# Finer PE waits on the split weights, an earlier first S5 C-product, and first-row transposes ahead of the LN1 tail

A Trainium2 kernel in raw Bass, reviewed for correctness before it was run.

## The reference

~~~python
import math
import jax, jax.numpy as jnp
from jax import lax
import numpy as np
D_MODEL = 2048
BATCH = 1
SEQ = 256
DEPTH = 1
GRID_W = 64
NA_HEADS = 8
NA_HEAD_DIM = 128
NA_WIDTH = NA_HEADS * NA_HEAD_DIM
NA_MAX_ROWS = 8
NA_COLS = 16
S5_GROUP = 16
S5_GROUPS = 64
S5_WIDTH = S5_GROUP * S5_GROUPS
S5_STATE = 64
D_FF = 256 * (-(-8 * D_MODEL // (3 * 256)))
IN_COLS = 3 * NA_WIDTH + S5_WIDTH + 2 * D_MODEL
LN_EPS = 1e-5
DEEPNORM_ALPHA = (2.0 * DEPTH) ** 0.25
DEEPNORM_BETA = (8.0 * DEPTH) ** -0.25
kernel_name = "hybrid_natten_s5_gated_deepnorm"
def _layer_norm(x, g, b):
    xf = x.astype(jnp.float32)
    mu = jnp.mean(xf, axis=-1, keepdims=True)
    var = jnp.mean(jnp.square(xf - mu), axis=-1, keepdims=True)
    y = (xf - mu) * lax.rsqrt(var + LN_EPS) * g.astype(jnp.float32) + b.astype(jnp.float32)
    return y.astype(x.dtype)
def _neighbourhood_attention(q, k, v, rpb):
    bsz, seq = q.shape[0], q.shape[1]
    rows = seq // GRID_W
    kh = min(NA_MAX_ROWS, rows)
    kw = NA_COLS
    grid = lambda t: t.reshape(bsz, rows, GRID_W, NA_HEADS, NA_HEAD_DIM)
    qg, kg, vg = grid(q), grid(k), grid(v)
    cols = jnp.arange(GRID_W)
    col_start = jnp.clip(cols - kw // 2, 0, GRID_W - kw)
    col_mask = (cols[None, :] >= col_start[:, None]) & (cols[None, :] < col_start[:, None] + kw)
    col_idx = jnp.clip(cols[None, :] - cols[:, None], -(kw - 1), kw - 1) + (NA_COLS - 1)
    rpb32 = rpb.astype(jnp.float32)
    scale = NA_HEAD_DIM ** -0.5
    def row_block(r):
        r0 = jnp.clip(r - kh // 2, 0, rows - kh)
        q_r = lax.dynamic_index_in_dim(qg, r, axis=1, keepdims=False)
        k_b = lax.dynamic_slice_in_dim(kg, r0, kh, axis=1)
        v_b = lax.dynamic_slice_in_dim(vg, r0, kh, axis=1)
        s = jnp.einsum("bqhd,bikhd->bhqik", q_r, k_b).astype(jnp.float32) * scale
        row_idx = r0 + jnp.arange(kh) - r + (NA_MAX_ROWS - 1)
        bias = rpb32[:, row_idx][:, :, col_idx].transpose(0, 2, 1, 3)
        s = jnp.where(col_mask[None, None, :, None, :], s + bias[None], -1e30)
        p = jax.nn.softmax(s.reshape(bsz, NA_HEADS, GRID_W, kh * GRID_W), axis=-1)
        p = p.reshape(s.shape).astype(v.dtype)
        return jnp.einsum("bhqik,bikhd->bqhd", p, v_b)
    out = lax.map(row_block, jnp.arange(rows))
    return out.transpose(1, 0, 2, 3, 4).reshape(bsz, seq, NA_WIDTH)
def _s5_scan(u, a_re, a_im, log_dt, b_re, b_im, c_re, c_im, reverse):
    f32 = jnp.float32
    lam = lax.complex(a_re.astype(f32), a_im.astype(f32))
    dt = jnp.exp(log_dt.astype(f32))[:, None]
    lam_bar = jnp.exp(lam * dt)
    b = lax.complex(b_re.astype(f32), b_im.astype(f32))
    b_bar = ((lam_bar - 1.0) / lam)[..., None] * b
    bu = jnp.einsum("blgc,gpc->blgp", u.astype(jnp.complex64), b_bar)
    a = jnp.broadcast_to(lam_bar, bu.shape)
    def combine(e1, e2):
        a1, s1 = e1
        a2, s2 = e2
        return a1 * a2, a2 * s1 + s2
    _, states = lax.associative_scan(combine, (a, bu), reverse=reverse, axis=1)
    return (jnp.einsum("blgp,gcp->blgc", states.real, c_re.astype(f32))
            - jnp.einsum("blgp,gcp->blgc", states.imag, c_im.astype(f32)))
def setup_inputs(seed: int = 0) -> dict:
    key = jax.random.key(seed)
    ks = jax.random.split(key, 32)
    f32 = jnp.float32
    L = DEPTH
    nrm = lambda k, shape, sc: jax.random.normal(k, shape, f32) * sc
    n = jnp.arange(S5_STATE, dtype=f32)
    return {
        "x": nrm(ks[0], (BATCH, SEQ, D_MODEL), 1.0),
        "w_in": nrm(ks[1], (L, D_MODEL, IN_COLS), D_MODEL ** -0.5),
        "b_gate": nrm(ks[2], (L, 2 * D_MODEL), 0.02),
        "na_rpb": nrm(ks[3], (L, NA_HEADS, 2 * NA_MAX_ROWS - 1, 2 * NA_COLS - 1), 0.1),
        "w_na_out": nrm(ks[4], (L, NA_WIDTH, D_MODEL), NA_WIDTH ** -0.5),
        "s5_a_re": -0.5 + nrm(ks[5], (L, 2, S5_GROUPS, S5_STATE), 0.01),
        "s5_a_im": math.pi * n + nrm(ks[6], (L, 2, S5_GROUPS, S5_STATE), 0.01),
        "s5_log_dt": jax.random.uniform(ks[7], (L, 2, S5_GROUPS), f32, math.log(1e-3), math.log(1e-1)),
        "s5_b_re": nrm(ks[8], (L, 2, S5_GROUPS, S5_STATE, S5_GROUP), (2 * S5_GROUP) ** -0.5),
        "s5_b_im": nrm(ks[9], (L, 2, S5_GROUPS, S5_STATE, S5_GROUP), (2 * S5_GROUP) ** -0.5),
        "s5_c_re": nrm(ks[10], (L, 2, S5_GROUPS, S5_GROUP, S5_STATE), (2 * S5_STATE) ** -0.5),
        "s5_c_im": nrm(ks[11], (L, 2, S5_GROUPS, S5_GROUP, S5_STATE), (2 * S5_STATE) ** -0.5),
        "s5_d": nrm(ks[12], (L, S5_GROUPS, S5_GROUP), 1.0),
        "w_glu": nrm(ks[13], (L, S5_WIDTH, S5_WIDTH), S5_WIDTH ** -0.5),
        "b_glu": nrm(ks[14], (L, S5_WIDTH), 0.02),
        "w_s5_out": nrm(ks[15], (L, S5_WIDTH, D_MODEL), S5_WIDTH ** -0.5),
        "w_out": nrm(ks[16], (L, D_MODEL, D_MODEL), DEEPNORM_BETA * D_MODEL ** -0.5),
        "ln1_g": 1.0 + nrm(ks[17], (L, D_MODEL), 0.02),
        "ln1_b": nrm(ks[18], (L, D_MODEL), 0.02),
        "w_ffn_gate": nrm(ks[19], (L, D_MODEL, D_FF), D_MODEL ** -0.5),
        "w_ffn_up": nrm(ks[20], (L, D_MODEL, D_FF), D_MODEL ** -0.5),
        "w_ffn_down": nrm(ks[21], (L, D_FF, D_MODEL), DEEPNORM_BETA * D_FF ** -0.5),
        "ln2_g": 1.0 + nrm(ks[22], (L, D_MODEL), 0.02),
        "ln2_b": nrm(ks[23], (L, D_MODEL), 0.02),
    }
def reference(x, w_in, b_gate, na_rpb, w_na_out, s5_a_re, s5_a_im, s5_log_dt, s5_b_re, s5_b_im,
              s5_c_re, s5_c_im, s5_d, w_glu, b_glu, w_s5_out, w_out, ln1_g, ln1_b,
              w_ffn_gate, w_ffn_up, w_ffn_down, ln2_g, ln2_b):
    bsz, seq, _ = x.shape
    splits = [NA_WIDTH, 2 * NA_WIDTH, 3 * NA_WIDTH, 3 * NA_WIDTH + S5_WIDTH,
              3 * NA_WIDTH + S5_WIDTH + D_MODEL]
    for l in range(DEPTH):
        proj = x @ w_in[l]
        q, k, v, u, g_att, g_ssm = jnp.split(proj, splits, axis=-1)
        g_att = jax.nn.sigmoid(g_att + b_gate[l, :D_MODEL])
        g_ssm = jax.nn.sigmoid(g_ssm + b_gate[l, D_MODEL:])
        heads = lambda t: t.reshape(bsz, seq, NA_HEADS, NA_HEAD_DIM)
        y_att = _neighbourhood_attention(heads(q), heads(k), heads(v), na_rpb[l]) @ w_na_out[l]
        ug = u.astype(jnp.float32).reshape(bsz, seq, S5_GROUPS, S5_GROUP)
        y_f = _s5_scan(ug, s5_a_re[l, 0], s5_a_im[l, 0], s5_log_dt[l, 0], s5_b_re[l, 0], s5_b_im[l, 0],
                       s5_c_re[l, 0], s5_c_im[l, 0], reverse=False)
        y_b = _s5_scan(ug, s5_a_re[l, 1], s5_a_im[l, 1], s5_log_dt[l, 1], s5_b_re[l, 1], s5_b_im[l, 1],
                       s5_c_re[l, 1], s5_c_im[l, 1], reverse=True)
        y_s = (y_f + y_b + s5_d[l].astype(jnp.float32) * ug).reshape(bsz, seq, S5_WIDTH).astype(x.dtype)
        y_s = jax.nn.gelu(y_s)
        y_s = y_s * jax.nn.sigmoid(y_s @ w_glu[l] + b_glu[l])
        y_ssm = y_s @ w_s5_out[l]
        mix = (g_att * y_att + g_ssm * y_ssm) @ w_out[l]
        h = _layer_norm(DEEPNORM_ALPHA * x + mix, ln1_g[l], ln1_b[l])
        ff = (jax.nn.silu(h @ w_ffn_gate[l]) * (h @ w_ffn_up[l])) @ w_ffn_down[l]
        x = _layer_norm(DEEPNORM_ALPHA * h + ff, ln2_g[l], ln2_b[l])
    return x
_drawn_inputs = setup_inputs
def setup_inputs(seed=0):
    import zlib
    import numpy as np
    out = dict(_drawn_inputs(seed))
    spreads = {}
    factors = {'b_gate': 52.792,
     'na_rpb': 8.0,
     's5_a_re': 64.0,
     's5_a_im': 60.592,
     's5_log_dt': 62.0,
     's5_b_re': 64.0,
     's5_b_im': 64.0,
     's5_c_re': 64.0,
     's5_c_im': 64.0,
     'b_glu': 56.612,
     'ln1_g': 2.712,
     'ln1_b': 2.726,
     'ln2_g': 8.015,
     'ln2_b': 8.153}
    for name, (base, spread) in spreads.items():
        noise = np.random.default_rng([zlib.crc32(name.encode()), seed]).standard_normal(out[name].shape)
        drawn = base * np.exp(spread * noise) if base else spread * noise
        out[name] = __import__('jax').numpy.asarray(drawn.astype(out[name].dtype))
    for name, factor in factors.items():
        out[name] = (out[name] * factor).astype(out[name].dtype)
    return out
~~~

## The kernel before

This version passed the check below.

Parts that the change does not touch are left out, as marked.

~~~python
from contextlib import ExitStack
import numpy as np
import concourse.bass as bass
from concourse import mybir
F32 = mybir.dt.float32
F32R = mybir.dt.float32r
I32 = mybir.dt.int32
ALU = mybir.AluOpType
ACT = mybir.ActivationFunctionType
AX = mybir.AxisListType
P = 128
T = 256
TT = T // P
D = 2048
KD = D // P
HEADS = 8
DH = 128
GRID_W = 64
ROWS = T // GRID_W
NA_ROWS = 8
WIN = 16
NW = HEADS * DH
SW = 1024
KS = SW // P
GROUPS = 64
GC = 16
NS = 64
DFF = 5632
KF = DFF // P
EPS = 1e-5
ALPHA = 2.0 ** 0.25
SCALE = DH ** -0.5
X_TO_W = {0: 0, 3: 1, 5: 2, 7: 3}
LAG_P = 3
LAG = 2
XP = 8
HC = 1024
RAW = 4
SPL = 3
PER_F = 12
TILES = 8
Q = 4
NB = T // Q
AT, BT = 4, 8
BASE = 2 * AT + 2 * BT
O_AC, O_AS, O_BC, O_BS = 0, AT, 2 * AT, 2 * AT + BT
BAND, SHIFT = 160, 96
TOK = np.arange(T).reshape(ROWS, GRID_W).T.reshape(-1)
H_U = 0
H_V = H_U + 2 * KS
H_LOOP = H_V + 2 * KS
H_NA1 = H_LOOP + PER_F * HEADS
H_GLU = H_NA1 + 8
H_NA2 = H_GLU + 8
H_S5O = H_NA2 + 8
H_WO = H_S5O + KD
H_FF = H_WO + 4 * (KD // 2)
H_DN = H_FF + 4 * KF
H_END = H_DN + 4 * (KF // 2)
N_U, N_V, N_LOOP = 0, 8, 12
N_NA1 = N_LOOP + 6 * HEADS
N_GLU, N_NA2, N_S5O = N_NA1 + 8, N_NA1 + 16, N_NA1 + 24
N_WO = N_S5O + KD
N_FF = N_WO + 8
N_DN = N_FF + 2 * KF
U_ORDER = [(0, 0), (1, 0), (2, 0), (0, 1), (1, 1), (2, 1)] + [(n, h) for n in range(3, KS) for h in range(2)]
FF_ORDER = [(0, 0), (1, 0), (2, 0), (3, 0), (0, 1), (1, 1), (2, 1), (3, 1), (4, 0), (4, 1), (5, 0), (5, 1)]
LN2_DVE, LN2_POOL = [0, 1, 2, 4, 5, 6], [3, 7]
LN2_BANKS = (0, 1, 2, 3, 6, 7)
U_EVAC = [i + LAG for i, (_, h) in enumerate(U_ORDER) if h == 1]
EXP_C = [1 / 2, 1 / 6, 1 / 24, 1 / 120, 1 / 720, 1 / 5040]
SIN_C = [-1 / 6, 1 / 120, -1 / 5040, 1 / 362880, -1 / 39916800, 1 / 6227020800]
COS_C = [-1 / 2, 1 / 24, -1 / 720, 1 / 40320, -1 / 3628800, 1 / 479001600]
MAGIC = 12582912.0
LN2_HI, LN2_LO = 0.693359375, -2.12194440e-4
TWO_PI = [6.28125, 0.0019340515136718750, 1.2556659146753e-06]
ROWS_N = tuple((d, j, j if d else Q - 1 - j) for d in range(2) for j in range(Q) if (j if d else Q - 1 - j) > 0)
def build(nc, wstream, xT, xtok, b_rows, b_states, c_rows, params, bias, cols, lnrows, out):
    ctx = ExitStack()
    with ctx:
# ... lines 81 to 83 left out
        def sem(name):
            return ctx.enter_context(nc.semaphore(name))
# ... lines 86 to 127 left out
        S = at("S", [P, TT, T + SHIFT], F32, 214.75)
        PT = at("PT", [P, TT, BAND], F32, 217.5)
# ... lines 130 to 141 left out
        ps = [ctx.enter_context(nc.psum_tensor(f"bank{i}", [P, 512], F32)) for i in range(8)]
        VB, YB, AB, WB = 3, 5, 6, 7
        u_dram = nc.dram_tensor("u_dram", [P, KS, T], F32, kind="Internal").ap()
        lam_dram = nc.dram_tensor("lam_dram", [Q - 1, 2 * KS, 2, 4, 2 * NS], F32, kind="Internal").ap()
        lag_dram = nc.dram_tensor("lag_dram", [P, 7 * 32], F32, kind="Internal").ap()
        v_dram = nc.dram_tensor("v_dram", [T, NW], F32, kind="Internal").ap()
# ... lines 148 to 182 left out
        stat_ready, sqrt_loaded, var_ready, sd_ready, ln_step, norm_ready = (
            sem(n) for n in ("stat_ready", "sqrt_loaded", "var_ready", "sd_ready", "ln_step", "norm_ready"))
        hT_odd, norm_second = sem("hT_odd"), sem("norm_second")
        hT_psum, hT_f32, hT_hi, hT_lo, h_step = (sem(n) for n in ("hT_psum", "hT_f32", "hT_hi", "hT_lo", "h_step"))
# ... lines 187 to 237 left out
        def _(sp):
            def load(m, c):
                if not (isinstance(m, int) and 12 * m + c < RAW):
                    sp.wait_ge(lo_ready, 12 * m + (c - RAW + 1))
                sp.dma_start(raw[:, c % RAW, :], wstream[bass.ds(12 * m + c, 1), :, :].rearrange("o p n -> p (o n)")
# ... lines 243 to 289 left out
            for f in range(HEADS):
                for j in range(PER_F):
# ... lines 292 to 313 left out
                    load(0, H_LOOP + PER_F * f + j)
            for c in range(H_NA1, H_S5O + KD):
                if c == H_S5O:
                    sp.wait_ge(ys_lo, 2)
                if c in (H_S5O, H_S5O + 2, H_S5O + 4, H_S5O + 6):
                    b = slice(256 * (c - H_S5O), 256 * (c - H_S5O) + 512)
                    sp.dma_start(hp[:, :, b], xtok[:, b].rearrange("(t p) n -> p t n", p=P)).then_inc(xtok_landed, 16)
                if c in (H_S5O + 8, H_S5O + 11):
                    n = (c - H_S5O - 8) // 3
                    sp.dma_start(lnrow[:, n, :], lnrows[n:n + 1, :].to_broadcast([P, D])).then_inc(ln1_landed, 16)
                load(0, c)
            for c in range(H_WO, H_FF + 4):
                load(0, c)
            n0 = (H_END - H_FF - 4) // 12
            c0 = H_FF + 4
            with sp.Fori(0, n0 // 2) as m:
                for c in range(c0, c0 + 12):
# ... lines 331 to 340 left out
            for n, i in enumerate(LN2_DVE):
                sp.wait_ge(ln2_dve, n + 1)
                t, b = i // 4, slice(i % 4 * 512, i % 4 * 512 + (256 if i == LN2_DVE[5] else 512))
                sp.dma_start(out[t * P:(t + 1) * P, b], hp[:, t, b]).then_inc(stored, 16)
            t, b = LN2_DVE[5] // 4, slice(LN2_DVE[5] % 4 * 512 + 256, LN2_DVE[5] % 4 * 512 + 512)
            sp.wait_ge(ln2_dve, 7)
            sp.dma_start(out[t * P:(t + 1) * P, b], hp[:, t, b]).then_inc(stored, 16)
            sp.wait_ge(stored, 16 * len(LN2_DVE) + 16)
            sp.wait_ge(pool_stored, 16 * len(LN2_POOL))
        @block.gpsimd
        def _(pool):
            pool.memset(ident[:, :], 0.0).then_inc(const_step, 1)
            pool.memset(eps1[:, :], EPS).then_inc(const_step, 1)
            pool.wait_ge(const_step, 2)
            pool.affine_select(out=ident[:, :], in_=ident[:, :], compare_op=ALU.not_equal, fill=1.0, base=0,
                               pattern=[[-1, P]], channel_multiplier=1).then_inc(const_step, 1)
            pool.memset(lrow[:, :, :, 0, :], 1.0).then_inc(rows_set, 1)
# ... lines 358 to 424 left out
            for n in range(8):
                v, b = hp[:, n // 4, n % 4 * 512:n % 4 * 512 + 512], slice(n % 4 * 512, n % 4 * 512 + 512)
                pool.wait_ge(mid_ready, 2 * n + 2)
                pool.tensor_tensor(v, v, lnrow[:, 0, b], ALU.mult).then_inc(h_step, 1)
# ... lines 429 to 433 left out
            for n, i in enumerate(LN2_POOL):
                v, b = hp[:, i // 4, i % 4 * 512:i % 4 * 512 + 512], slice(i % 4 * 512, i % 4 * 512 + 512)
                pool.wait_ge(ln2_norm, n + 1)
                pool.tensor_tensor(v, v, lnrow[:, 0, b], ALU.mult).then_inc(ln2_mul, 1)
# ... lines 438 to 440 left out
        def _(act):
            def split_hi(m, c):
                act.wait_ge(raw_landed[c % RAW], 48 * m + 16 * (c // RAW + 1))
                if not (isinstance(m, int) and 12 * m + c < SPL):
                    act.wait_ge(w_used, 12 * m + (c - SPL + 1))
                act.activation(whi[:, c % SPL, :], raw[:, c % RAW, :], ACT.Copy).then_inc(hi_ready, 1)
            def store_v(b):
                act.wait_ge(uv_copied, KS + 2 * b + 2)
# ... lines 449 to 459 left out
            def spread_c(f):
# ... lines 461 to 465 left out
                for g in range(2):
                    h = slice(64 * g, 64 * g + 64)
                    act.activation(cp[h, f % 2, :, :, :, 16 * g:16 * g + 16].rearrange("p r t j n -> p (r t) j n"),
                                   cm[h, :, :].rearrange("p i (t j n) -> p (i t) j n", j=Q + 1, n=16), ACT.Copy
                                   ).then_inc(c_spread, 1)
            def decay_row(f):
                if f == 0:
# ... lines 473 to 500 left out
            for i in range(XP):
                act.wait_ge(x_landed[i], 16)
                act.activation(act16[:, 2 * i:2 * i + 2, 0, :], xraw[:, 2 * i:2 * i + 2, :], ACT.Copy).then_inc(x_hi, 1)
                if i < 2:
                    act.wait_ge(raw_landed[0] if i else half_landed, 16)
                    act.activation(whi[:, 0, 512 * i:512 * i + 512], raw[:, 0, 512 * i:512 * i + 512], ACT.Copy
                                   ).then_inc(hi_ready if i else half_hi, 1)
                elif i in X_TO_W and X_TO_W[i] < 3:
                    split_hi(0, X_TO_W[i])
# ... lines 510 to 677 left out
            for j in range(KD):
                split_hi(0, H_S5O + j)
                cross(N_S5O + j - LAG_P, H_S5O + j - LAG_P + 1)
                if j >= LAG_P + 1:
                    mix_split(j - LAG_P - 1)
# ... lines 683 to 695 left out
            def cross_gate(m, i, b, c):
                act.wait_ge(w_used, 12 * m + (H_FF + c + 1))
                act.activation(gsum[:, b, :], ps[bank_of(N_FF + 2 * i)][:, T:2 * T], ACT.Copy).then_inc(g_cross, 1)
            def cross_up(n, i, b, used):
                act.wait_ge(w_used, used)
                if not isinstance(n, int) or n >= 2:
                    act.wait_ge(mid_ready, n - 1)
                act.activation(usum[:, b, :], ps[bank_of(N_FF + (2 * i + 1) % 6)][:, T:2 * T], ACT.Copy).then_inc(u_cross, 1)
            def gate(n, i, b):
                act.wait_ge(g_summed, n + 1)
                if not isinstance(n, int) or n >= 3:
                    act.wait_ge(mid_ready, n - 2)
                act.activation(ev[:, i, :], gsum[:, b, :], ACT.Silu).then_inc(g_silu, 1)
# ... lines 709 to 714 left out
            for c in range(2):
                split_hi(0, H_FF + c)
            root(0, 1)
            def normalise_second(b):
                v = hp[:, 1, b * 512:(b + 1) * 512]
                act.activation(v, v, ACT.Identity, scale=lnm[:, 1, 2:3], bias=lnm[:, 1, 3:4]).then_inc(norm_second, 1)
            act.wait_ge(ln_step, 4)
            normalise_second(1)
            for g in range(8):
# ... lines 724 to 732 left out
                if g in (3, 5):
                    split_hi(0, H_FF + 2 + (g - 3) // 2)
            for c in range(4, 12):
                split_hi(0, H_FF + c)
                if c == 6:
                    cross_gate(0, 0, 0, 4)
                if c == 7:
                    gate(0, 0, 0)
                    cross_up(0, 0, 0, H_FF + 6)
                if c == 8:
                    mid_split_hi(0, 0)
                    cross_gate(0, 1, 1, 6)
                if c == 9:
                    gate(1, 1, 1)
                    cross_up(1, 1, 1, H_FF + 8)
                if c == 10:
                    mid_split_hi(1, 1)
                if c == 11:
                    cross_gate(0, 2, 0, 9)
            def ff(m, p, count=3):
                for i in range(count):
                    for q in range(4):
                        split_hi(m, H_FF + 4 * i + q)
                        if q == 0:
                            gate(3 * m + i - 1, (i - 1) % 3, (p + i + 1) % 2)
                        if q == 1:
                            cross_up(3 * m + i - 1, (i - 1) % 3, (p + i + 1) % 2, 12 * m + (H_FF + 4 * i))
                        if q == 2:
                            mid_split_hi(3 * m + i - 1, (i - 1) % 3)
# ... lines 762 to 782 left out
            for t in range(TT):
# ... lines 784 to 787 left out
                act.wait_ge(ln_step, 6 + 2 * t)
                v = hp[:, t, 1536:D]
                act.activation(v, v, ACT.Identity, scale=lnm[:, t, 2:3], bias=lnm[:, t, 6:7]).then_inc(ln2_norm, 1)
                if t == 0:
                    root(1, 1)
            for n, i in enumerate(LN2_POOL):
                t, b = i // 4, slice(i % 4 * 512, i % 4 * 512 + 512)
                act.wait_ge(ln2_pool, n + 1)
                act.dma_start(out[t * P:(t + 1) * P, b], hp[:, t, b]).then_inc(pool_stored, 16)
        @block.vector
        def _(dve):
            def split_lo(m, c):
                dve.wait_ge(hi_ready, 12 * m + (c + 1))
                dve.tensor_tensor(wlo[:, c % SPL, :], raw[:, c % RAW, :], whi[:, c % SPL, :].bitcast(F32), ALU.subtract
                                  ).then_inc(lo_ready, 1)
# ... lines 803 to 899 left out
                    a, b = prods(4)
                    tt(lk[:, 0, 1:Q + 1, :], a[:, 0], a[:, 1], ALU.add)
                    tt(lk[:, 1, 1:Q + 1, :], b[:, 0], b[:, 1], ALU.subtract)
                else:
                    ts(lk[:, 0, 0, :], KR, 1.0, None, ALU.mult)
                    ts(lk[:, 1, 0, :], KI, -1.0, None, ALU.mult)
                    tt(H1, EX, EX, ALU.mult)
                    tt(r4[:, :], H1, H1, ALU.mult)
                    dve.tensor_copy(H2, EX).then_inc(par_done, 1)
            def form_c(f, part):
                wide = lambda v: v.rearrange("p (t j n) -> p t j n", j=Q + 1, n=16)
                cr, ci = (cn[:, f % 2, i, :, :].rearrange("p t (o n) -> p t o n", o=1)
                          .to_broadcast([P, TILES, Q + 1, 16]) for i in range(2))
                powers = [lk[:, i, :, TILES * f:TILES * f + TILES].rearrange("p j (t o) -> p t j o", o=1)
                          .to_broadcast([P, TILES, Q + 1, 16]) for i in range(2)]
                if part == 0:
                    dve.wait_ge(bc_staged[f % 2], 16 * (f // 2) + 16)
                    if f >= 1:
                        dve.wait_ge(s_ready, 2 * f)
                    for r in range(2):
                        dve.tensor_tensor(wide(cm[:, r, :]), cr, powers[r], ALU.mult).then_inc(c_prod, 1)
                else:
                    if f >= 1:
                        dve.wait_ge(b_formed, 2 * f + 2)
                    for r in range(2):
                        dve.tensor_tensor(wide(tmp[:, r, :]), ci, powers[1 - r], ALU.mult).then_inc(c_prod, 1)
                    dve.wait_ge(c_prod, 4 * f + 3)
                    dve.tensor_tensor(cm[:, 0, :], cm[:, 0, :], tmp[:, 0, :], ALU.subtract).then_inc(c_formed, 1)
                    dve.wait_ge(c_prod, 4 * f + 4)
                    dve.tensor_tensor(cm[:, 1, :], cm[:, 1, :], tmp[:, 1, :], ALU.add).then_inc(c_formed, 1)
            def form_b(f, part):
                br, bi = (bt[:, i:i + 1, :, :].to_broadcast([P, 2, TILES, NS]) for i in range(2))
                rows = lrow[:, :, :, :, :].rearrange("p d q r n -> p r (d q) n")
                first = pt[:, :, :].rearrange("p (r a) n -> p r (a n)", r=2)
                w = wb[:, :, :, :].rearrange("p r t n -> p r (t n)")
                if part == 0:
                    dve.wait_ge(bt_staged, 16 * f + 16)
# ... lines 937 to 949 left out
            def table(f):
# ... lines 951 to 962 left out
                if f > 0:
                    dve.wait_ge(s_ready, 2 * f)
                half = [pt[:, i, :].rearrange("p (t n) -> p t n", t=TILES) for i in range(4)]
                dve.tensor_tensor(ef[:, 0, :, NB // 2:NB], half[0], half[2], ALU.subtract).then_inc(tab_ready, 1)
# ... lines 967 to 998 left out
            for i in range(XP):
                dve.wait_ge(x_hi, i + 1)
                low(act16[:, 2 * i:2 * i + 2, 1, :], xraw[:, 2 * i:2 * i + 2, :], act16[:, 2 * i:2 * i + 2, 0, :], x_lo)
                if i < 2:
                    b = slice(512 * i, 512 * i + 512)
                    dve.wait_ge(hi_ready if i else half_hi, 1)
                    low(wlo[:, 0, b], raw[:, 0, b], whi[:, 0, b], lo_ready if i else half_lo)
                elif i in X_TO_W and X_TO_W[i] < 3:
                    split_lo(0, X_TO_W[i])
# ... lines 1008 to 1014 left out
            for j in range(LAG, 16):
                split_lo(0, H_V + j)
                parameters(H_V + j)
                if j in (8, 9):
                    form_c(0, j - 8)
                if j in (13, 14):
                    form_b(0, j - 13)
# ... lines 1022 to 1028 left out
            def scan(f, d):
# ... lines 1030 to 1032 left out
                z = sb[:, d, :, :]
                dve.wait_ge(c_spread, 2 * f + 2)
                if i > 0:
                    dve.wait_ge(s_ready, i)
                dve.wait_ge(e_ready, f + 1)
                dve.wait_ge(v_ready, i + 1)
# ... lines 1039 to 1049 left out
            def turn_back(f, d):
# ... lines 1051 to 1056 left out
                dve.wait_ge(p_formed, 2 * i + 2)
                dve.tensor_tensor(z, mt[:, 0, :, :], mt[:, 1, :, :], ALU.add).then_inc(s_ready, 1)
            def finish(f):
                dve.wait_ge(y_done, 2 * f + 2)
# ... lines 1061 to 1084 left out
            for f in range(HEADS):
                for j in range(PER_F):
# ... lines 1087 to 1089 left out
                    if j == 5 and f == 0:
                        form_b(1, 0)
                    if j == 6 and f + 1 < KS:
                        form_b(f + 1, 1)
                    if j == 9 and f + 1 < KS:
                        table(f + 1)
                    if j in (1, 3):
                        scan(f, j // 2)
                    if j in (2, 4):
                        turn_back(f, j // 2 - 1)
                    if j == (10 if f < HEADS - 1 else 8):
                        softmax_max(f)
                    if j == (11 if f < HEADS - 1 else 9):
                        softmax_inverse(f)
                    if j == 11 and f + 2 < KS:
                        form_b(f + 2, 0)
                    if j == 10:
                        finish(f)
                    if f + 1 < KS and j in (5, 7):
                        form_c(f + 1, j // 2 - 2)
                    if j in (0, 2) and f > 0:
                        loop_add(f - 1, 4 + j // 2)
                    if j in (4, 6, 8, 10):
                        loop_add(f, j // 2 - 2)
            def add_cross(n):
                k = n - N_NA1
                dve.wait_ge(x_cross, k + 1)
                dve.tensor_tensor(xsum[:, k % 4, :], ps[bank_of(n)][:, 0:T], xsum[:, k % 4, :], ALU.add).then_inc(x_summed, 1)
            def na_mult(t):
                k = t if t < 8 else t + 8
                dve.wait_ge(x_summed, k + 1)
                dve.wait_ge(ga_sig, t + 1)
                dve.tensor_tensor(ga[:, t, :], xsum[:, k % 4, :], ga[:, t, :], ALU.mult).then_inc(na_gated, 1)
            for j in range(8):
                split_lo(0, H_NA1 + j)
                if j == 0:
                    attn_low(HEADS - 1)
                if j in (0, 2):
# ... lines 1128 to 1173 left out
            for j in range(KD):
                split_lo(0, H_S5O + j)
                if j < LAG_P:
                    add_cross(N_S5O - LAG_P + j)
# ... lines 1178 to 1185 left out
            def add_residual(n, h, t, b):
                if b == 3 and t == 0:
                    dve.wait_ge(first_row, 1 if n < N_DN else 2)
                else:
                    dve.wait_ge(w_used, h + 1)
                v = hp[:, t, b * 512:(b + 1) * 512]
                dve.scalar_tensor_tensor(out=v, in0=v, scalar=ALPHA, in1=ps[bank_of(n)][:, :], op0=ALU.mult, op1=ALU.add
                                         ).then_inc(res_added, 1)
            def block_stats(n, t, b):
                dve.wait_ge(*taken(n))
                dve.bn_stats(stats[:, t, b, :], hp[:, t, b * 512:(b + 1) * 512]).then_inc(stat_ready, 1)
            def times_gain(t, b):
                v = hp[:, t, b * 512:(b + 1) * 512]
                dve.wait_ge(stat_ready, 8 + 2 * b + t + 1)
                dve.tensor_tensor(v, v, lnrow[:, 0, b * 512:(b + 1) * 512], ALU.mult).then_inc(ln2_gain, 1)
# ... lines 1201 to 1222 left out
            def normalise(b, rows):
                for t in rows:
                    v = hp[:, t, b * 512:(b + 1) * 512]
                    dve.tensor_scalar(v, v, lnm[:, t, 2:3], lnm[:, t, 3:4], ALU.mult, ALU.add).then_inc(norm_ready, 1)
            def gain_odd(g):
                t = 2 * g + 1
# ... lines 1229 to 1237 left out
            normalise(0, [0])
            split_lo(0, H_FF)
            residual(N_WO + 7, H_WO + 31, 1, 3)
            variance(0, 1)
# ... lines 1242 to 1246 left out
            for g in range(8):
# ... lines 1248 to 1253 left out
                if g in (3, 4, 6):
                    split_lo(0, H_FF + 1 + (g - 2) // 2)
            def ff(m, p, count=3):
                for i in range(count):
                    for q in range(4):
                        split_lo(m, H_FF + 4 * i + q)
                        if q == 1:
                            up(3 * m + i - 1, (i - 1) % 3, (p + i + 1) % 2)
# ... lines 1262 to 1278 left out
            for c in range(4, 12):
                split_lo(0, H_FF + c)
                if c == 6:
                    gate_sum(0, 0, 0)
# ... lines 1283 to 1313 left out
            residual(N_DN + 6, H_DN + 87, 0, 3)
            variance(1, 0)
            scale_shift(1, 0)
            residual(N_DN + 7, H_DN + 87, 1, 3)
            variance(1, 1)
            for n, i in enumerate(LN2_DVE):
                t, b = i // 4, slice(i % 4 * 512, i % 4 * 512 + 512)
                if n == 1:
                    scale_shift(1, 1)
                dve.wait_ge(ln2_row, n + 1)
                dve.wait_ge(ln2_gain, 6)
                for h in range(2 if n == 5 else 1):
                    w = 256 if n == 5 else 512
                    v = hp[:, t, b.start + h * w:b.start + (h + 1) * w]
                    dve.scalar_tensor_tensor(out=v, in0=v, scalar=lnm[:, t, 2:3], in1=ps[LN2_BANKS[n]][:, h * w:(h + 1) * w],
                                             op0=ALU.mult, op1=ALU.add).then_inc(ln2_dve, 1)
        @block.tensor
        def _(pe):
            def wait_split(m, c):
                pe.wait_ge(lo_ready, 12 * m + (c + 1))
            def prod_w(m, c, act, k0, kn, bank, start, stop, ready=None):
                s = c % SPL
                for i in range(kn):
                    if ready:
                        ready(k0 + i)
                    both = act[:, k0 + i, :, :].rearrange("p h n -> p (h n)")
                    pe.matmul(bank[:, :], whi[:, s, i * P:(i + 1) * P], both, start=start and i == 0, stop=stop and i == kn - 1)
                for i in range(kn):
                    mm = pe.matmul(bank[:, 0:T], wlo[:, s, i * P:(i + 1) * P], act[:, k0 + i, 0, :], start=False,
                                   stop=stop and i == kn - 1, skip_group_check=True)
                mm.then_inc(w_used, 1)
            def prod_b(c, act, k0, banks, start, stop):
                s = c % SPL
                for n in range(2 * TT):
                    t, i = n % 2, n // 2
                    hi, lo = (w[:, s, i * 512:(i + 1) * 512] for w in (whi, wlo))
                    a = act[:, k0 + i, 0, t * P:(t + 1) * P]
                    b = act[:, k0 + i, 1, t * P:(t + 1) * P]
                    pe.matmul(banks[t][:, :], a, hi, start=start and i == 0, stop=False)
                    pe.matmul(banks[t][:, :], a, lo, start=False, stop=False)
                    mm = pe.matmul(banks[t][:, :], b, hi, start=False, stop=stop and i == 1)
                mm.then_inc(w_used, 1)
            def prod_b_rows(c0, act, k0, banks, between=None):
                for t in range(TT):
                    for m in range(SPL):
                        c = c0 + m
# ... lines 1360 to 1365 left out
                            b = act[:, k0 + 2 * m + i, 1, t * P:(t + 1) * P]
                            pe.matmul(banks[t][:, :], a, hi, start=False, stop=False)
                            pe.matmul(banks[t][:, :], a, lo, start=False, stop=False)
                            mm = pe.matmul(banks[t][:, :], b, hi, start=False, stop=m == SPL - 1 and i == 1)
                        if t == 1:
                            mm.then_inc(w_used, 1)
                            if between and m == SPL - 2:
                                between()
                    if t == 0:
                        mm.then_inc(first_row, 1)
            def wait_bank(n):
                o = bank_before(n)
                if o is not None:
                    pe.wait_ge(*taken(o))
            def x_split(kt):
                if kt % 2 == 0:
                    pe.wait_ge(x_lo, kt // 2 + 1)
                if kt == 4:
                    wait_split(0, 0)
            def keep_busy(bank, count):
                for i in range(count):
                    pe.matmul(bank[:, 0:T], S[:, 0, 0:P], S[:, 0, 0:T], start=True, stop=True)
            pe.wait_ge(warm_ready, 1)
            keep_busy(ps[7], 7)
            for j, (n, h) in enumerate(U_ORDER):
                if h == 0:
                    wait_bank(N_U + n)
                if j == 0:
                    pe.wait_ge(half_lo, 1)
                else:
                    wait_split(0, j)
                prod_w(0, j, act16, 8 * h, 8, ps[bank_of(N_U + n)], h == 0, h == 1,
                       x_split if n == 0 else None)
            def turn_lam():
                pe.wait_ge(lam_ready, 1)
                pe.wait_ge(const_step, 3)
                pe.wait_ge(uv_copied, 8)
                for i in range(4):
                    mm = pe.transpose(ps[WB][:, i * P:(i + 1) * P],
                                      lp[:, i % 2, i // 2 * 2:i // 2 * 2 + 2, :].rearrange("p n g -> p (n g)"), ident[:, :])
                mm.then_inc(lam_turned, 1)
            def blocks(f):
                if f == 0:
                    pe.wait_ge(lam_kept, 2)
                else:
                    pe.wait_ge(w_evac, f)
                pe.wait_ge(bs_turned, f + 1)
                pe.wait_ge(c_spread, 2 * f + 2)
                for d in range(2):
                    for r in range(2):
# ... lines 1416 to 1438 left out
            def s5_out(f, d):
                if d == 0:
# ... lines 1441 to 1445 left out
                    for j in range(Q):
                        for q in range(4):
                            pe.matmul(ps[YB][32 * q:32 * q + 32, j * NB:j * NB + NB], tb[:, q, j, :], u4[:, f % 2, q, :],
                                      start=j == 0, stop=False, skip_group_check=True)
                pe.wait_ge(s_ready, 2 * f + d + 1)
                for j in range(Q):
                    for r in range(2):
# ... lines 1453 to 1468 left out
            def transposes(f):
                pe.wait_ge(p_ready, 2 * f + 2)
                flat = S[:, :, :].rearrange("p t n -> p (t n)")
                pe.transpose(ps[AB][:, 0:P], flat[:, 0:P], ident[:, :])
                pe.transpose(ps[AB][:, P:BAND], flat[0:32, T:T + P], ident[0:32, 0:32])
                pe.transpose(ps[AB][:, BAND:BAND + P], flat[:, P:T], ident[:, :])
                mm = pe.transpose(ps[AB][:, BAND + P:BAND + T], flat[:, T + P:2 * T], ident[:, :])
                mm.then_inc(tr_ready, 1)
            def attend(f):
# ... lines 1478 to 1488 left out
                wait_split(0, H_V + j)
                prod_b(H_V + j, act16, 2 * (j % 8), [ps[bank_of(n)], ps[bank_of(n + 1)]], j % 8 == 0, j % 8 == 7)
                if j == 4:
                    turn_lam()
                if j == 13:
                    blocks(0)
                if j == 15:
                    s5_in(0)
            for f in range(HEADS):
                for j in range(PER_F):
                    o = j // 2
                    n = N_LOOP + o
                    if j % 2 == 0:
                        if f == 0 and o < 3:
                            wait_bank(n)
                        else:
                            pe.wait_ge(loop_copied, 6 * f + (o - 2))
                    c = H_LOOP + PER_F * f + j
                    wait_split(0, c)
                    prod_w(0, c, act16, 8 * (j % 2), 8, ps[bank_of(n)], j % 2 == 0, j % 2 == 1)
                    if f > 0 and j == 1:
                        attend(f - 1)
                    if j == (7 if f < HEADS - 1 else 5):
                        scores(f)
                    if j == 7:
                        s5_out(f, 0)
                        s5_out(f, 1)
                    if j == (11 if f < HEADS - 1 else 9):
                        transposes(f)
                    if f + 1 < KS and j == 10:
                        s5_in(f + 1)
                        blocks(f + 1)
                    if j == 10 and f == HEADS - 1:
                        attend(f)
            def last_head(kt):
                if kt == HEADS - 1:
                    pe.wait_ge(att_lo, HEADS)
            for j in range(24):
                h, n = H_NA1 + j, N_NA1 + j
                if j == 8:
                    pe.wait_ge(ys_lo, 2)
                if j == 3:
                    pe.wait_ge(v_read, 4 * KS)
                if j == 5:
                    pe.wait_ge(w_evac, KS)
                wait_bank(n)
                wait_split(0, h)
                prod_w(0, h, act8b if 8 <= j < 16 else act8a, 0, 8, ps[bank_of(n)], True, True,
                       last_head if j == 0 else None)
            for j in range(KD):
                wait_bank(N_S5O + j)
                wait_split(0, H_S5O + j)
                if j == 0:
                    pe.wait_ge(glu_lo, KS)
                prod_w(0, H_S5O + j, act8b, 0, 8, ps[bank_of(N_S5O + j)], True, True)
            for j in range(32 - SPL):
                n = N_WO + 2 * (j // 8)
                if j % 8 == 0:
                    wait_bank(n)
                    wait_bank(n + 1)
                wait_split(0, H_WO + j)
                if j < 8:
                    pe.wait_ge(mix_lo, 2 * j + 2)
                prod_b(H_WO + j, act16, 2 * (j % 8), [ps[bank_of(n)], ps[bank_of(n + 1)]], j % 8 == 0, j % 8 == 7)
            prod_b_rows(H_WO + 32 - SPL, act16, 16 - 2 * SPL, [ps[bank_of(N_WO + 6)], ps[bank_of(N_WO + 7)]])
            def h_rows(g):
                pe.wait_ge(norm_ready, (3, 3, 5, 7)[g // 2])
                if g >= 2:
                    pe.wait_ge(norm_second, 1)
                if g < 2:
                    pe.wait_ge(res_added, 8)
                else:
                    pe.wait_ge(hT_f32, g - 1)
                    pe.wait_ge(hT_odd, g - 1)
                for e in range(2):
                    for t in range(TT):
                        mm = pe.transpose(ps[4 + 2 * e + g % 2][:, t * P:(t + 1) * P],
                                          hp[:, t, (2 * g + e) * P:(2 * g + e + 1) * P], ident[:, :])
                mm.then_inc(hT_psum, 1)
            def h_split(kt):
                if kt % 2 == 0:
                    if 2 <= kt < 8:
                        h_rows(2 + kt // 2)
                    pe.wait_ge(hT_lo, kt // 2 + 1)
            pe.wait_ge(res_added, 6)
            keep_busy(ps[0], 9)
            for g in range(3):
                h_rows(g)
            for c, (o, h) in enumerate(FF_ORDER):
                if h == 0:
                    wait_bank(N_FF + o)
                wait_split(0, H_FF + c)
                prod_w(0, H_FF + c, act16, 8 * h, 8, ps[bank_of(N_FF + o)], h == 0, h == 1,
                       h_split if o == 0 else None)
                if c < 2:
                    h_rows(6 + c)
            def ff(m, count=3):
                for i in range(count):
                    for q in range(4):
                        n = N_FF + 2 * i + q // 2
                        if q % 2 == 0:
                            pe.wait_ge(g_silu if q == 0 else mid_ready, 3 * m + (i - 2))
                        wait_split(m, H_FF + 4 * i + q)
                        prod_w(m, H_FF + 4 * i + q, act16, 8 * (q % 2), 8, ps[bank_of(n)], q % 2 == 0, q % 2 == 1)
            with pe.Fori(1, KF // 3) as m:
                ff(m)
            ff(KF // 3, KF % 3)
            def turn_shift(t):
                pe.wait_ge(ln_step, 6 + 2 * t)
                pe.transpose(ps[4][0:2, t * P:(t + 1) * P], lnm[:, t, 6:8], ident[:, :]).then_inc(ln2_turned, 1)
            for j in range(4 * (KF // 2) - SPL):
                b, i = divmod(j, KF // 2)
                n = N_DN + 2 * b
                if i == 0:
                    wait_bank(n)
                    wait_bank(n + 1)
                wait_split(0, H_DN + j)
                if b == 0:
                    pe.wait_ge(mid_lo, 2 * i + 2)
                prod_b(H_DN + j, mid, 2 * i, [ps[bank_of(n)], ps[bank_of(n + 1)]], i == 0, i == KF // 2 - 1)
            prod_b_rows(H_END - SPL, mid, KF - 2 * SPL, [ps[bank_of(N_DN + 6)], ps[bank_of(N_DN + 7)]], lambda: turn_shift(0))
# ... lines 1610 to 1617 left out
def kernel(**inputs):
# ... lines 1619 to 1670 left out
    args = {n: nc.dram_tensor(n, v.shape, F32, kind="ExternalInput").ap() for n, v in arrays.items()}
    out = nc.dram_tensor("out", (T, D), F32, kind="ExternalOutput").ap()
# ... lines 1673 to 1678 left out
~~~

## The change

The tensor engine should start a chunk's high-part matmuls as soon as ScalarE has written `whi`, and wait for VectorE's `wlo` only before the correction matmuls. `form_c(1, 0)` moves from slot 5 to slot 0 of the first head to level VectorE's load, with its wait restated as "the previous `cm` has been spread". The row-0 transposes of the first four 128-column blocks of `h` are issued as soon as that block is normalised. They replace some of the `keep_busy` filler matmuls.

~~~diff
--- before.py
+++ after.py
@@ -914,9 +914,9 @@
                           .to_broadcast([P, TILES, Q + 1, 16]) for i in range(2)]
                 if part == 0:
                     dve.wait_ge(bc_staged[f % 2], 16 * (f // 2) + 16)
                     if f >= 1:
-                        dve.wait_ge(s_ready, 2 * f)
+                        dve.wait_ge(c_spread, 2 * f)
                     for r in range(2):
                         dve.tensor_tensor(wide(cm[:, r, :]), cr, powers[r], ALU.mult).then_inc(c_prod, 1)
                 else:
                     if f >= 1:
@@ -1104,10 +1104,10 @@
                     if j == 11 and f + 2 < KS:
                         form_b(f + 2, 0)
                     if j == 10:
                         finish(f)
-                    if f + 1 < KS and j in (5, 7):
-                        form_c(f + 1, j // 2 - 2)
+                    if f + 1 < KS and j in (5 if f else 0, 7):
+                        form_c(f + 1, j // 6)
                     if j in (0, 2) and f > 0:
                         loop_add(f - 1, 4 + j // 2)
                     if j in (4, 6, 8, 10):
                         loop_add(f, j // 2 - 2)
@@ -1328,17 +1328,26 @@
                     dve.scalar_tensor_tensor(out=v, in0=v, scalar=lnm[:, t, 2:3], in1=ps[LN2_BANKS[n]][:, h * w:(h + 1) * w],
                                              op0=ALU.mult, op1=ALU.add).then_inc(ln2_dve, 1)
         @block.tensor
         def _(pe):
+            def wait_hi(m, c):
+                pe.wait_ge(hi_ready, 12 * m + (c + 1))
             def wait_split(m, c):
                 pe.wait_ge(lo_ready, 12 * m + (c + 1))
             def prod_w(m, c, act, k0, kn, bank, start, stop, ready=None):
                 s = c % SPL
+                if isinstance(m, int) and 12 * m + c == 0:
+                    pe.wait_ge(half_hi, 1)
+                else:
+                    wait_hi(m, c)
                 for i in range(kn):
                     if ready:
                         ready(k0 + i)
                     both = act[:, k0 + i, :, :].rearrange("p h n -> p (h n)")
                     pe.matmul(bank[:, :], whi[:, s, i * P:(i + 1) * P], both, start=start and i == 0, stop=stop and i == kn - 1)
+                if isinstance(m, int) and 12 * m + c == 0:
+                    pe.wait_ge(half_lo, 1)
+                wait_split(m, c)
                 for i in range(kn):
                     mm = pe.matmul(bank[:, 0:T], wlo[:, s, i * P:(i + 1) * P], act[:, k0 + i, 0, :], start=False,
                                    stop=stop and i == kn - 1, skip_group_check=True)
                 mm.then_inc(w_used, 1)
@@ -1380,21 +1389,17 @@
             def x_split(kt):
                 if kt % 2 == 0:
                     pe.wait_ge(x_lo, kt // 2 + 1)
                 if kt == 4:
-                    wait_split(0, 0)
+                    wait_hi(0, 0)
             def keep_busy(bank, count):
                 for i in range(count):
                     pe.matmul(bank[:, 0:T], S[:, 0, 0:P], S[:, 0, 0:T], start=True, stop=True)
             pe.wait_ge(warm_ready, 1)
             keep_busy(ps[7], 7)
             for j, (n, h) in enumerate(U_ORDER):
                 if h == 0:
                     wait_bank(N_U + n)
-                if j == 0:
-                    pe.wait_ge(half_lo, 1)
-                else:
-                    wait_split(0, j)
                 prod_w(0, j, act16, 8 * h, 8, ps[bank_of(N_U + n)], h == 0, h == 1,
                        x_split if n == 0 else None)
             def turn_lam():
                 pe.wait_ge(lam_ready, 1)
@@ -1503,9 +1508,8 @@
                             wait_bank(n)
                         else:
                             pe.wait_ge(loop_copied, 6 * f + (o - 2))
                     c = H_LOOP + PER_F * f + j
-                    wait_split(0, c)
                     prod_w(0, c, act16, 8 * (j % 2), 8, ps[bank_of(n)], j % 2 == 0, j % 2 == 1)
                     if f > 0 and j == 1:
                         attend(f - 1)
                     if j == (7 if f < HEADS - 1 else 5):
@@ -1531,14 +1535,12 @@
                     pe.wait_ge(v_read, 4 * KS)
                 if j == 5:
                     pe.wait_ge(w_evac, KS)
                 wait_bank(n)
-                wait_split(0, h)
                 prod_w(0, h, act8b if 8 <= j < 16 else act8a, 0, 8, ps[bank_of(n)], True, True,
                        last_head if j == 0 else None)
             for j in range(KD):
                 wait_bank(N_S5O + j)
-                wait_split(0, H_S5O + j)
                 if j == 0:
                     pe.wait_ge(glu_lo, KS)
                 prod_w(0, H_S5O + j, act8b, 0, 8, ps[bank_of(N_S5O + j)], True, True)
             for j in range(32 - SPL):
@@ -1550,8 +1552,12 @@
                 if j < 8:
                     pe.wait_ge(mix_lo, 2 * j + 2)
                 prod_b(H_WO + j, act16, 2 * (j % 8), [ps[bank_of(n)], ps[bank_of(n + 1)]], j % 8 == 0, j % 8 == 7)
             prod_b_rows(H_WO + 32 - SPL, act16, 16 - 2 * SPL, [ps[bank_of(N_WO + 6)], ps[bank_of(N_WO + 7)]])
+            def h_first(g):
+                pe.wait_ge(norm_ready, 1)
+                for e in range(2):
+                    pe.transpose(ps[4 + 2 * e + g % 2][:, 0:P], hp[:, 0, (2 * g + e) * P:(2 * g + e + 1) * P], ident[:, :])
             def h_rows(g):
                 pe.wait_ge(norm_ready, (3, 3, 5, 7)[g // 2])
                 if g >= 2:
                     pe.wait_ge(norm_second, 1)
@@ -1560,9 +1566,9 @@
                 else:
                     pe.wait_ge(hT_f32, g - 1)
                     pe.wait_ge(hT_odd, g - 1)
                 for e in range(2):
-                    for t in range(TT):
+                    for t in range(1 if g < 2 else 0, TT):
                         mm = pe.transpose(ps[4 + 2 * e + g % 2][:, t * P:(t + 1) * P],
                                           hp[:, t, (2 * g + e) * P:(2 * g + e + 1) * P], ident[:, :])
                 mm.then_inc(hT_psum, 1)
             def h_split(kt):
@@ -1570,15 +1576,16 @@
                     if 2 <= kt < 8:
                         h_rows(2 + kt // 2)
                     pe.wait_ge(hT_lo, kt // 2 + 1)
             pe.wait_ge(res_added, 6)
-            keep_busy(ps[0], 9)
+            for g in range(2):
+                h_first(g)
+            keep_busy(ps[0], 5)
             for g in range(3):
                 h_rows(g)
             for c, (o, h) in enumerate(FF_ORDER):
                 if h == 0:
                     wait_bank(N_FF + o)
-                wait_split(0, H_FF + c)
                 prod_w(0, H_FF + c, act16, 8 * h, 8, ps[bank_of(N_FF + o)], h == 0, h == 1,
                        h_split if o == 0 else None)
                 if c < 2:
                     h_rows(6 + c)
@@ -1587,9 +1594,8 @@
                     for q in range(4):
                         n = N_FF + 2 * i + q // 2
                         if q % 2 == 0:
                             pe.wait_ge(g_silu if q == 0 else mid_ready, 3 * m + (i - 2))
-                        wait_split(m, H_FF + 4 * i + q)
                         prod_w(m, H_FF + 4 * i + q, act16, 8 * (q % 2), 8, ps[bank_of(n)], q % 2 == 0, q % 2 == 1)
             with pe.Fori(1, KF // 3) as m:
                 ff(m)
             ff(KF // 3, KF % 3)
~~~

## The check

The check is the build for the chip, then a run in the instruction-level simulator with its race detector on. The run must end, and the outputs must be finite and agree with the reference within bounds. The ways it can end:

A. it passes
B. a data race: two accesses to the same memory (SBUF, PSUM or DRAM) that nothing orders, a PSUM bank conflict among them
C. a semaphore race: a wait that different increments can meet, or an increment or clear that is not ordered with a wait and can change what the wait sees
D. deadlock or hang: instructions wait on each other for ever, whether the build finds the cycle, the simulator stops, or the run times out
E. NaN or inf turns up in an output or on the way
F. wrong values: finite, but they differ from the reference by more than the check allows
G. a read of memory that was never written or still holds another tile's data, or an access out of bounds
H. the build refuses the kernel: no space, an operand or instruction that the hardware rules do not allow, or a check of the builder such as low-precision accumulation
I. the chip stops the program with an error

## The review, before the run

**Split waits in `prod_w`.** `hi_ready` and `lo_ready` advance once per chunk, so `12 * m + (c + 1)` is the right target for both, including inside `Fori`.
- Chunk 0 is covered. `half_hi` guards columns 0–511, `wait_hi(0, 0)` at `kt == 4` guards the rest, and `half_lo` plus `wait_split` precede the low matmuls.
- Slot reuse still holds. ACT rewrites `whi` after `w_used` reaches c-2, and PE gives that increment only after waiting on `lo_ready`. DVE rewrites `wlo` after `hi_ready`, which carries the same order.
- No PE wait moves earlier, so this part adds no deadlock.

**Orderings formerly implied by the early `lo_ready` wait.**
- At NA1 j=0, `last_head` guards only kt=7. Heads 0–6 now rest on `lo_ready` ≥ 128 from loop chunk 127. `attn_low(6)` should precede that on DVE.
- GLU has `ys_lo`, S5O has `glu_lo`, and the first FF outputs have `h_split`.
- FF banks are guarded by `g_silu` and `mid_ready` at 3m+i-2, exactly three outputs back. Loop banks use `loop_copied` at 6f+o-2. Safe.

**`h_first`.** `norm_ready` ≥ 1 comes from `normalise(0, [0])`, which writes `hp[:, 0, 0:512]`. That is exactly what g=0,1 read.
- `h_rows` then does only t=1 for g<2, and `hT_psum` still follows both halves.
- The banks are 4, 6, 5 and 7. At that point the `N_WO+7` residual may be pending, since DVE issues it after `normalise(0, [0])`. The old path waited `res_added` 8.
- This is safe only if `bank_of(N_WO+7)` is outside 4–7. The guard `res_added` 6 before `keep_busy(ps[0], …)` suggests bank 0 belongs to the third WO pair, which would put the last pair in 2 and 3. The mapping is not shown, so some risk remains.

**`form_c` (least trusted).** The slot arithmetic is right: `j // 6` gives 0 for 0 and 5, and 1 for 7. `c_prod` still runs 4f+2, then 4f+4. `c_spread` ≥ 2f does mean ACT has read the previous `cm`.

The old wait was different: `dve.wait_ge(s_ready, 2 * f)`, all scans and `turn_back`s of head f-1 complete. Part 0 writes only `cm`. `scan` in turn opens with `dve.wait_ge(c_spread, 2 * f + 2)`, though its visible operands include nothing that `spread_c` produces, and PE already waits `c_spread` in `blocks`.

These two waits fit one reading: `cm` and the scan scratch (`mt`) share bytes.
- `scan(f)` may overwrite `cm` only after `spread_c(f)`.
- `form_c(f+1)` may overwrite the scratch only after `turn_back(f, 1)`.
- Buffers are placed by hand through `at(..., address)`, `u` and `v` are spilled to DRAM, and `PT` ends at 218.75 KiB. Sharing within the loop is therefore likely.

Under that reading, at f=0 the DVE order becomes `form_c(1,0)` at j=0, `scan(0,0)` at j=1, `turn_back` at j=2, `scan(0,1)` at j=3, `turn_back` at j=4, and `form_c(1,1)` at j=7. The scans overwrite the products that part 1 reads. No wait in `scan` mentions `c_prod`.

For f≥1, part 0 at j=5 would overwrite scratch that `turn_back(f,1)` at j=4 is still reading, with no `s_ready` wait. This code waits even on same-engine write-after-read: `times_gain` waits `stat_ready` after `bn_stats`. An unwaited overlap should therefore be reported as a race before any comparison. If the buffers are disjoint, the change is sound; the allocation lines are not shown.

**Staging.** `form_c(1,0)` at j=0 needs `bc_staged[1]` ≥ 16. If SP issued that load after loop slot 5, its `lo_ready` waits would close a cycle. Double-buffered `cn` makes early staging likely.

**Other.** Shapes, dtypes and numerics are unchanged, apart from when the work is issued.

Chances: A 38%, B 45%, C 1%, D 4%, E 1%, F 8%, G 1%, H 1%, I 1%.

Forecast: B.

## The result

The version failed with a data race.

~~~text
RaceCondition: Single-core race (core 0)
WRITE(mt_76) without proper synchronization with prior op WRITE(cm_77) which is DVE instruction #156, but this WRITE is only synchronized with DVE instructions through #154.
Prior Instruction I-3377 : DVE TensorTensor wait:S[c_spread]>=2 out=[dt.float32@cm_77_set:[[1280, 128], [1, 640]]] in=[dt.float32@cn_87_set+256:[[512, 128], [16, 8], [0, 5], [1, 16]], dt.float32@lk_79_set+8:[[640, 128], [1, 8], [64, 5], [0, 16]]] op=AluOpType.mult  update:S[c_prod]++1
Current Instruction I-3384 : DVE TensorTensor wait:S[v_ready]>=1 out=[dt.float32@mt_76_set:[[1024, 128], [1, 512]]] in=[dt.float32@bank3_set:[[512, 128], [1, 512]], dt.float32@ef_74_set:[[2048, 128], [0, 2], [1, 256]]] op=AluOpType.mult  update:S[v_read]++1
~~~

## The repair

A later version passed the same check. Against the failing version:

~~~diff
--- before.py
+++ after.py
@@ -909,19 +909,19 @@
             def form_c(f, part):
                 wide = lambda v: v.rearrange("p (t j n) -> p t j n", j=Q + 1, n=16)
                 cr, ci = (cn[:, f % 2, i, :, :].rearrange("p t (o n) -> p t o n", o=1)
                           .to_broadcast([P, TILES, Q + 1, 16]) for i in range(2))
                 powers = [lk[:, i, :, TILES * f:TILES * f + TILES].rearrange("p j (t o) -> p t j o", o=1)
                           .to_broadcast([P, TILES, Q + 1, 16]) for i in range(2)]
                 if part == 0:
                     dve.wait_ge(bc_staged[f % 2], 16 * (f // 2) + 16)
                     if f >= 1:
-                        dve.wait_ge(c_spread, 2 * f)
+                        dve.wait_ge(s_ready, 2 * f)
                     for r in range(2):
                         dve.tensor_tensor(wide(cm[:, r, :]), cr, powers[r], ALU.mult).then_inc(c_prod, 1)
                 else:
                     if f >= 1:
                         dve.wait_ge(b_formed, 2 * f + 2)
                     for r in range(2):
                         dve.tensor_tensor(wide(tmp[:, r, :]), ci, powers[1 - r], ALU.mult).then_inc(c_prod, 1)
                     dve.wait_ge(c_prod, 4 * f + 3)
                     dve.tensor_tensor(cm[:, 0, :], cm[:, 0, :], tmp[:, 0, :], ALU.subtract).then_inc(c_formed, 1)
@@ -1081,38 +1081,38 @@
                 v = loop_home(f, o)
                 dve.wait_ge(loop_cross, 6 * f + o + 1)
                 dve.tensor_tensor(v, ps[bank_of(N_LOOP + o)][:, 0:T], v, ALU.add).then_inc(loop_copied, 1)
             dve.wait_ge(col_landed, 16)
             for f in range(HEADS):
                 for j in range(PER_F):
                     split_lo(0, H_LOOP + PER_F * f + j)
                     if j == 4 and f > 0:
                         attn_low(f - 1)
-                    if j == 5 and f == 0:
+                    if j == 0 and f == 0:
                         form_b(1, 0)
                     if j == 6 and f + 1 < KS:
                         form_b(f + 1, 1)
                     if j == 9 and f + 1 < KS:
                         table(f + 1)
                     if j in (1, 3):
                         scan(f, j // 2)
                     if j in (2, 4):
                         turn_back(f, j // 2 - 1)
                     if j == (10 if f < HEADS - 1 else 8):
                         softmax_max(f)
                     if j == (11 if f < HEADS - 1 else 9):
                         softmax_inverse(f)
                     if j == 11 and f + 2 < KS:
                         form_b(f + 2, 0)
                     if j == 10:
                         finish(f)
-                    if f + 1 < KS and j in (5 if f else 0, 7):
-                        form_c(f + 1, j // 6)
+                    if f + 1 < KS and j in (5, 7):
+                        form_c(f + 1, j // 2 - 2)
                     if j in (0, 2) and f > 0:
                         loop_add(f - 1, 4 + j // 2)
                     if j in (4, 6, 8, 10):
                         loop_add(f, j // 2 - 2)
             def add_cross(n):
                 k = n - N_NA1
                 dve.wait_ge(x_cross, k + 1)
                 dve.tensor_tensor(xsum[:, k % 4, :], ps[bank_of(n)][:, 0:T], xsum[:, k % 4, :], ALU.add).then_inc(x_summed, 1)
             def na_mult(t):
~~~

## Which parts matter

Each of these was run through the same check:

- only the part of the repair at lines 918 to 918 (from `dve.wait_ge(c_spread, 2 * f)`) of the failing version: deadlocked ("DeadlockException: Deadlock detected! / simulate(): machine quiescent with 26 timeline(s) still parked — deadlock: /   core 0 I-1095: parked on SemWait { wait: SyncWait { sync_type: semaphore, id: 149, ant_name: Some("bp_prod"), wait_mode: sem_ge_imm, wait_value: Some(4), wait_reg: None }, receive_overhead_ns: 8 }")
- only the part of the repair at lines 1090 to 1090 (from `if j == 5 and f == 0:`) of the failing version: failed with a data race, as before
- only the part of the repair at lines 1108 to 1109 (from `if f + 1 < KS and j in (5 if f else 0, 7):`) of the failing version: failed with a data race ("RaceCondition: Single-core race (core 0) / WRITE(cm_77) without proper synchronization with prior op READ(mt_76) which is DVE instruction #175, but this WRITE is only synchronized with DVE instructions through #174. / Prior Instruction I-3415 : DVE TensorTensor wait:S[p_formed]>=4 out=[dt.float32@sb_78_set+512:[[1024, 128], [1, 512]]] in=[dt.float32@mt_76_set:[[1024, 128], [1, 512]], dt.float32@mt_76_set+512:[[1024, 128], [1, 512]]] op=AluOpType.add  update:S[s_ready]++1")
- the repair without its part at lines 918 to 918 (from `dve.wait_ge(c_spread, 2 * f)`) of the failing version: failed with a data race ("RaceCondition: Single-core race (core 0) / WRITE(cm_77) without proper synchronization with prior op READ(mt_76) which is DVE instruction #177, but this WRITE is only synchronized with DVE instructions through #176. / Prior Instruction I-3422 : DVE TensorTensor wait:S[p_formed]>=4 out=[dt.float32@sb_78_set+512:[[1024, 128], [1, 512]]] in=[dt.float32@mt_76_set:[[1024, 128], [1, 512]], dt.float32@mt_76_set+512:[[1024, 128], [1, 512]]] op=AluOpType.add  update:S[s_ready]++1")
- the repair without its part at lines 1090 to 1090 (from `if j == 5 and f == 0:`) of the failing version: passed the check
- the repair without its part at lines 1108 to 1109 (from `if f + 1 < KS and j in (5 if f else 0, 7):`) of the failing version: deadlocked ("DeadlockException: Deadlock detected! / simulate(): machine quiescent with 26 timeline(s) still parked — deadlock: /   core 0 I-1108: parked on SemWait { wait: SyncWait { sync_type: semaphore, id: 149, ant_name: Some("bp_prod"), wait_mode: sem_ge_imm, wait_value: Some(6), wait_reg: None }, receive_overhead_ns: 8 }")

## Why

`form_c(1, 0)` writes `cm` at a time when the scan scratch `mt` owns the same bytes. The allocation lines are left out above, but the tool reports a conflict between `mt_76` and `cm_77`, so the two tensors overlap.

**How the message arises**
- The prior instruction reads `lk_79_set+8` and `cn_87_set+256`, which match `TILES * f` and `f % 2` at f=1. It waits on `c_spread` >= 2, the new `2 * f`. It is therefore the r=0 product of `form_c(1, 0)`.
- The changed line `j in (5 if f else 0, 7)` issues it at head f=0, slot j=0.
- The current instruction waits on `v_ready` >= 1, which is `i + 1` at i=0, and it reads bank 3, which is `VB`. It is an `mt` write in `scan(0, 0)`, at slot j=1.
- The printed waits of that scan are `c_spread` >= 2, `e_ready` and `v_ready`. `c_spread` >= 2 is met by the spread of head 0, before `form_c(1, 0)` counts for anything. None of the three waits names `c_prod`.

The missing wait is only half of the fault. Part 1 of `form_c(1, ·)` runs at j=7 and reads `cm[:, 0, :]` and `cm[:, 1, :]`. The scans at j=1 and j=3 write `mt` in between. Even a perfectly ordered run would lose those products wherever the bytes overlap.

**A second fault lies behind the first**
The wait in `form_c` changed from `s_ready` to `c_spread`. `c_spread` says that ACT has read the old `cm`. It says nothing of DVE having finished with `mt`. `s_ready` >= 2f is reached by the last `turn_back` of head f-1, which reads `mt`.

The run that restored only the slots shows this. `WRITE(cm_77)` races with a `READ(mt_76)` that waits on `p_formed` >= 4. That is `2 * i + 2` at i=1, so it is `turn_back(0, 1)` at j=4, against `form_c(1, 0)` at j=5. The failing version has the same pattern for later heads, but the check stopped before reaching it.

**What the repair needs**
- Restoring the `s_ready` wait alone deadlocks. `form_c(1, 0)` at j=0 waits on DVE for `s_ready` >= 2. The second increment comes from `turn_back(0, 1)` at j=4, later in the same DVE stream. The tool names a timeline parked on `bp_prod`, whose lines are left out. That it is parked as a consequence is an inference.
- Restoring the slots alone still races, as above. The repair without the wait also races.
- The repair without the slots deadlocks.
- The repair without the `form_b(1, 0)` move passes, and that move alone leaves the race as it was. The move has nothing to do with the fault.

Of this repair's parts, the wait and the slots are therefore both necessary, and together they are enough to pass the check. They cure the fault. `cm` is written only after `mt` is dead, and the next `scan` writes `mt` only after `spread_c` has read the finished `cm`.

A `c_prod` wait in `scan` would at most quiet the first report while the products were still overwritten (not run).

The split `whi`/`wlo` waits and `h_first` stay in the passing versions, so they play no part. How many bytes `cm` and `mt` share is not shown.

## On a chip

It would do harm: DVE issues the scan's `mt` writes between the two parts of `form_c(1, ·)`, so head 1's C products would be overwritten in the shared bytes and its S5 output would be wrong. This rests on the code order and on the overlap the tool reports; no chip run is shown.

## The review in hindsight

The forecast was right, and the review named the cause before the run. The deciding step was to compare what the replaced wait had guaranteed with what `scan` waits for: `scan` opens with `c_spread`, "though its visible operands include nothing that `spread_c` produces". From that it inferred that "`cm` and the scan scratch (`mt`) share bytes", and it listed the f=0 slot order. That order gives exactly the pair the tool reported.

Its second conflict, `form_c` part 0 at j=5 against `turn_back` at j=4, is the one shown at f=0 when only the slots were restored.

It kept 38% for A because the allocation lines were left out, which is a fair reservation. Its doubt about the banks that `h_first` writes was closed by the passing version, which keeps `h_first`. Its doubt about `bc_staged` was closed by the failing run, in which `form_c(1, 0)` did get past that wait.

## What to carry to other kernels

Before replacing a semaphore wait with one that looks more direct, list everything the old wait guaranteed, including that another tensor in the same bytes is no longer in use. A wait on a value that the waiting instructions do not read can be a sign of shared storage. When a producer is moved earlier, check every write to the overlapping tensor up to the last read of the product. Check also that its waits are not fed by later instructions of the same engine: here the old wait at the new slot deadlocked.
